# A change to a kernel

A Trainium2 kernel in Tile. Each change is traced through the code before it is run; then its result is given, and at the end why.

## The inputs

From the reference program:

~~~python
D_MODEL = 1024
BATCH = 1
SEQ = 1024
DEPTH = 2
GRID_W = 64
CTX_LEN = 256
N_MIXERS = 2
D_FF = 4 * D_MODEL
CONV_W = 3
ML_HEADS = 8
ML_DV = D_MODEL // ML_HEADS
ML_DQK = ML_DV // 2
ML_QK_COLS = 2 * ML_HEADS * ML_DQK
ML_QKV_COLS = ML_QK_COLS + ML_HEADS * ML_DV
ML_PROJ_COLS = ML_QKV_COLS + ML_HEADS * ML_DV
ML_CHUNK = 128
EPS = 1e-6
N_CONV_LAYERS = (DEPTH + N_MIXERS - 1) // N_MIXERS
N_MLSTM_LAYERS = DEPTH // N_MIXERS
kernel_name = 'hybrid_shortconv_mlstm_dit'
_drawn_inputs = setup_inputs
def setup_inputs(seed: int = 0) -> dict:
    key = jax.random.key(seed)
    ks = jax.random.split(key, 20)
    f32 = jnp.float32
    def nrm(k, shape, fan_in):
        return jax.random.normal(k, shape, f32) * (fan_in ** -0.5)
    x = jax.random.normal(ks[0], (BATCH, SEQ, D_MODEL), f32)
    c = jax.random.normal(ks[1], (BATCH, D_MODEL), f32)
    ctx = jax.random.normal(ks[2], (BATCH, CTX_LEN, D_MODEL), f32)
    c_ctx = jax.random.normal(ks[3], (D_MODEL,), f32)
    norm_w = 1.0 + 0.02 * jax.random.normal(ks[4], (DEPTH, 4, D_MODEL), f32)
    mod_w = nrm(ks[5], (DEPTH, D_MODEL, 6 * D_MODEL), D_MODEL)
    mod_b = 0.01 * jax.random.normal(ks[6], (DEPTH, 6 * D_MODEL), f32)
    mlp_w1 = nrm(ks[7], (DEPTH, D_MODEL, D_FF), D_MODEL)
    mlp_w2 = nrm(ks[8], (DEPTH, D_FF, D_MODEL), D_FF)
    conv_w_in = nrm(ks[9], (N_CONV_LAYERS, D_MODEL, 3 * D_MODEL), D_MODEL)
    conv_w = nrm(ks[10], (N_CONV_LAYERS, CONV_W, D_MODEL), CONV_W)
    conv_w_out = nrm(ks[11], (N_CONV_LAYERS, D_MODEL, D_MODEL), D_MODEL)
    ml_w_qkvo = nrm(ks[12], (N_MLSTM_LAYERS, D_MODEL, ML_PROJ_COLS), D_MODEL)
    ml_w_if = nrm(ks[13], (N_MLSTM_LAYERS, 2, D_MODEL, 2 * ML_HEADS), D_MODEL)
    ig_b = 0.1 * jax.random.normal(ks[14], (N_MLSTM_LAYERS, 2, ML_HEADS), f32)
    fg_b = jnp.linspace(3.0, 6.0, ML_HEADS, dtype=f32) + 0.1 * jax.random.normal(ks[15], (N_MLSTM_LAYERS, 2, ML_HEADS), f32)
    ml_b_if = jnp.concatenate([ig_b, fg_b], axis=-1)
    ml_norm_w = 1.0 + 0.02 * jax.random.normal(ks[16], (N_MLSTM_LAYERS, ML_HEADS * ML_DV), f32)
    ml_w_out = nrm(ks[17], (N_MLSTM_LAYERS, ML_HEADS * ML_DV, D_MODEL), ML_HEADS * ML_DV)
    return {'x': x, 'c': c, 'ctx': ctx, 'c_ctx': c_ctx, 'norm_w': norm_w, 'mod_w': mod_w, 'mod_b': mod_b,
            'mlp_w1': mlp_w1, 'mlp_w2': mlp_w2, 'conv_w_in': conv_w_in, 'conv_w': conv_w,
            'conv_w_out': conv_w_out, 'ml_w_qkvo': ml_w_qkvo, 'ml_w_if': ml_w_if, 'ml_b_if': ml_b_if,
            'ml_norm_w': ml_norm_w, 'ml_w_out': ml_w_out}
def setup_inputs(seed=0):
    import zlib
    import numpy as np
    out = dict(_drawn_inputs(seed))
    spreads = {}
    factors = {}
    for name, (base, spread) in spreads.items():
        noise = np.random.default_rng([zlib.crc32(name.encode()), seed]).standard_normal(out[name].shape)
        drawn = base * np.exp(spread * noise) if base else spread * noise
        out[name] = __import__('jax').numpy.asarray(drawn.astype(out[name].dtype))
    for name, factor in factors.items():
        out[name] = (out[name] * factor).astype(out[name].dtype)
    return out
~~~

## The kernel

This version passes the check below. Parts that the changes do not touch are left out, as marked.

~~~python
from contextlib import ExitStack
import concourse.bass as bass
import concourse.tile as tile
from concourse import mybir
from concourse.masks import make_identity
from concourse._compat import with_exitstack
F32 = mybir.dt.float32
F32R = mybir.dt.float32r
AF = mybir.ActivationFunctionType
ALU = mybir.AluOpType
PSUM = bass.MemoryType.PSUM
P = 128
D = 1024
KD = D // P
CTX = 256
SEQ = 1024
TOK = CTX + SEQ
NT = TOK // P
NCT = CTX // P
DFF = 4096
EPS = 1e-6
HEADS = 8
PASSES = ((0, 0), (0, 1), (1, 0))
C_NORM = 0
C_MODB = 64
C_CONV = 160
C_MLN = 184
C_C = 192
C_GB = 208
N_COLS = 209
# ... lines 31 to 50 left out
):
    nc = tc.nc
    pool = lambda name, **kw: tc.tile_pool(name=name, reuse_waits="tile", **kw)
    cpool = ctx.enter_context(pool("const", bufs=1))
    ident = cpool.tile([P, P], F32, name="ident")
    make_identity(nc, ident)
    cols = cpool.tile([P, N_COLS], F32, name="cols")
    nc.sync.dma_start(cols, cols_in)
    sel = cpool.tile([4, 2], F32, name="sel")
    nc.vector.tensor_add(sel, ident[0:4, 0:4:2], ident[0:4, 1:4:2])
    mhalf = cpool.tile([P, 8], F32, name="mhalf")
    nc.gpsimd.memset(mhalf, -0.5)
    AB = cpool.tile([P, 2, 2, 2, 2, 8], F32, name="AB")
    hold = {}
    def new_hT(es):
        hold["hT"] = es.enter_context(pool("hT", bufs=1, side="right")).tile([P, KD, 2, TOK], F32R, name="hT")
# ... lines 67 to 71 left out
    w_d = tc.dram_tile([2, HEADS, SEQ], F32, name="w_d")
# ... lines 73 to 76 left out
    ringA = ctx.enter_context(pool("ringA", bufs=1))
    small = ctx.enter_context(pool("small", bufs=4))
    acc = ctx.enter_context(pool("acc", bufs=6, space=PSUM))
    tp = ctx.enter_context(pool("tp", bufs=2, space=PSUM))
    NA = 8
    ring = {"n": 0, "slots": []}
    def set_ring(extra=None, n=0, first=0):
        ring["slots"] = [(ringA, i) for i in range(NA)] + [(extra, NA + i) for i in range(n)]
        ring["n"] = first
    def slot(shape):
        pl, i = ring["slots"][ring["n"] % len(ring["slots"])]
        ring["n"] += 1
        return pl.tile(shape, F32R, tag=f"w{i}", name=f"w{i}")
    def split(src, n):
        w = [slot([P, n]) for _ in range(2)]
        nc.scalar.copy(w[0], src)
        nc.vector.tensor_sub(w[1], src, w[0].bitcast(F32))
        return w
    def load_w(src, rp=rawp):
        n = src.shape[-1]
        raw = rp.tile([P, 1024], F32, tag="raw", name="raw")[:, 0:n]
        nc.sync.dma_start(raw, src)
        return split(raw, n)
    def piece(src):
        w = slot([P, 2, 512])
        nc.scalar.copy(w[:, 0], src)
        nc.vector.tensor_sub(w[:, 1], src, w[:, 0].bitcast(F32))
        return w
    def mm_feat(ps, w, t0, n):
        for k in range(KD):
            for i, (a, b) in enumerate(PASSES):
                nc.tensor.matmul(
                    ps,
                    w[a][:, k * P : (k + 1) * P],
                    hold["hT"][:, k, b, t0 : t0 + n],
                    start=(k == 0 and i == 0),
                    stop=(k == KD - 1 and i == 2),
                )
    sig = small.tile([P, 16], F32, tag="sig", name="sig", bufs=1)
    nc.scalar.activation(sig, cols[:, C_C : C_C + 16], AF.Sigmoid)
    sil = cpool.tile([P, 16], F32, name="sil")
    nc.vector.tensor_mul(sil, sig, cols[:, C_C : C_C + 16])
    c4 = cpool.tile([P, KD, 4], F32R, name="c4")
    sil4 = cpool.tile([P, KD, 4], F32, name="sil4")
    nc.gpsimd.memset(sil4, 0.0)
    DIRECT = (0, 1, 2, 3)
# ... lines 123 to 127 left out
    def mod_cols(l, p, src, nv, tp):
# ... lines 129 to 136 left out
        cc = small.tile([P, 2, 8], F32, tag="cc", name="cc", bufs=2)
# ... lines 138 to 141 left out
        g = small.tile([P, 2, 8], F32, tag="cc", name="g", bufs=2)
        nc.vector.tensor_mul(g[:, 0:nv], cc[:, 0:nv], nw)
        pt = tp.tile([P, 512], F32, tag="tp", name="pg")
        nc.tensor.transpose(pt[0 : 8 * nv, 0:P], g[:, 0:nv].rearrange("p v k -> p (v k)"), ident)
        gr = small.tile([16, P], F32, tag="gr", name="gr", bufs=1)
        nc.scalar.copy(gr[0 : 8 * nv], pt[0 : 8 * nv, 0:P])
        nc.sync.dma_start(gate_d[l, n, 0:nv].rearrange("v (k c) -> (v k) c", c=P), gr[0 : 8 * nv])
    def mod_chunk(kk, tp, P0, rps):
        srcs = [mod0[kk, :, h * 1024 : (h + 1) * 1024] for h in range(2)]
        ps = tp.tile([P, 512], F32, tag="tp", name="mod")
        if kk in DIRECT:
            ws = [rps[h].tile([P, 1024], F32, tag="raw", name="raw") for h in range(2)]
# ... lines 154 to 168 left out
        row = P0.tile([4, 256], F32, tag="row", name="row")
# ... lines 170 to 177 left out
        cc = small.tile([P, 2], F32, tag="cc0", name="cc0", bufs=2)
        nc.vector.tensor_add(cc, ps[:, 258:260], mb(1))
        nc.vector.scalar_tensor_tensor(AB[:, 0, 0, 0, :, kk], cc, 1.0, nw, ALU.add, ALU.mult)
    def mod_dve(l, p, tp, MD):
        nv = 2 if l == 0 or p < 2 else 1
        ac = [MD.tile([P, D], F32, tag=f"macc{v}", name="macc") for v in range(nv)]
        for k in range(KD):
            raw = MD.tile([P, D], F32, tag="mraw", name="mraw", bufs=2)
# ... lines 186 to 192 left out
        mc = small.tile([P, 2, 8], F32, tag="mc", name="mc", bufs=2)
        def column(v):
            for h in range(2):
                pt = tp.tile([P, 512], F32, tag="tp", name="pm")
                for k in range(4):
                    kk = 4 * h + k
                    nc.tensor.transpose(pt[:, k * P : (k + 1) * P], ac[v][:, kk * P : (kk + 1) * P], ident)
                nc.vector.reduce_sum(
                    mc[:, v, 4 * h : 4 * h + 4], pt.rearrange("p (k c) -> p k c", c=P), axis=mybir.AxisListType.X
                )
            if v == nv - 1:
                mod_cols(l, p, mc[:, 0:nv], nv, tp)
        return [lambda v=v: column(v) for v in range(nv)]
    def rstd_of(ss, n, scale=1.0 / D):
        r = small.tile([P, 8], F32, tag="rstd", name="rstd", bufs=8)
        nc.gpsimd.tensor_scalar(r[:, 0:n], ss, scale, EPS, ALU.mult, ALU.add)
        nc.gpsimd.tensor_tensor(r[:, 0:n], r[:, 0:n], mhalf[:, 0:n], ALU.pow)
        return r
    def unit(xt, xn, jk):
        ss = small.tile([P, 1], F32, tag="ss", name="ss")
        nc.scalar.activation(jk, xt, AF.Square, accum_out=ss)
        r = rstd_of(ss, 1)
        nc.vector.tensor_scalar(xn, xt, r[:, 0:1], None, ALU.mult)
    def pre_norm(xts, xns, junk, t, l, n, T, tp):
# ... lines 217 to 219 left out
        W = nt * P
# ... lines 221 to 223 left out
        def rest(tp=tp, tag="tp"):
            for k0 in range(0, KD, per):
                pt = tp.tile([P, 512], F32, tag=tag, name="pt")
                val = T.tile([P, per, W], F32, tag="val", name="val")
                for k in range(per):
                    for i, xn in enumerate(xns):
                        o = k * W + i * P
                        nc.tensor.transpose(pt[:, o : o + P], xn[:, (k0 + k) * P : (k0 + k + 1) * P], ident)
                for k in range(per):
                    nc.scalar.activation(
                        val[:, k],
                        pt[:, k * W : (k + 1) * W],
                        AF.Identity,
                        scale=AB[:, l, n, 0, v, k0 + k : k0 + k + 1],
                        bias=AB[:, l, n, 1, v, k0 + k : k0 + k + 1],
                    )
                hh = hold["hT"][:, k0 : k0 + per, :, T0 : T0 + W]
                nc.vector.tensor_copy(hh[:, :, 0], val)
                nc.vector.tensor_sub(hh[:, :, 1], val, hh[:, :, 0].bitcast(F32))
        return rest
    def post_norm(ys, xsrc, G, T, tt):
        xt = T.tile([P, D], F32, tag="xt", name="xt")
        nc.sync.dma_start(xt, xsrc)
        ss = small.tile([P, 2], F32, tag="ss2", name="ss2")
        for h in range(2):
            nc.scalar.activation(tt[:, h * 512 : (h + 1) * 512], ys[h], AF.Square, accum_out=ss[:, h : h + 1])
        s1 = small.tile([P, 1], F32, tag="ss", name="s1")
# ... lines 251 to 257 left out
    class Gates:
        def __init__(self, T, l, n):
            self.T, self.l, self.n, self.v = T, l, n, None
        def __call__(self, t):
            v = 1 if t < NCT else 0
            if v != self.v:
                self.v = v
                self.G = self.T.tile([P, D], F32, tag="G", name="G", bufs=1)
                nc.sync.dma_start(self.G, gate_d[self.l, self.n, v].partition_broadcast(P))
            return self.G
    PIECE = {1: 0, 2: 1, 4: 2, 5: 3, 6: 4, 7: 5, 3: 6}
    def sums(a11, a12, a21, a22, S):
        nc.vector.tensor_add(S[0], a21, a22)
        nc.vector.tensor_sub(S[1], S[0], a11)
        nc.vector.tensor_sub(S[2], a11, a21)
        nc.vector.tensor_sub(S[3], a12, S[1])
    def pre_norm2(xns, t, l, tp):
        v = 1 if t < NCT else 0
        def rest(A, c0, pl, tag, m):
            for k0 in range(0, 4, m):
                val, S = [pl.tile([P, 4, m, P], F32, tag=tag, name=nm) for nm in ("val2", "S2")]
                for kk in range(m):
                    pt = tp.tile([P, 512], F32, tag="tp", name="pt2")
                    for j in range(2):
                        k = k0 + kk + 4 * j
                        for i in range(2):
                            o = (2 * j + i) * P
                            nc.tensor.transpose(pt[:, o : o + P], xns[i][:, k * P : (k + 1) * P], ident)
                    for j in range(2):
                        k = k0 + kk + 4 * j
                        nc.scalar.activation(
                            val[:, 1:3, kk] if j else val[:, 0::3, kk],
                            pt[:, j * 256 : (j + 1) * 256].rearrange("p (i c) -> p i c", c=P),
                            AF.Identity,
                            scale=AB[:, l, 1, 0, v, k : k + 1],
                            bias=AB[:, l, 1, 1, v, k : k + 1],
                        )
                sums(val[:, 0], val[:, 1], val[:, 3], val[:, 2], [S[:, i] for i in range(4)])
                for src, i0, n in ((val, 0, 3), (S, 3, 4)):
                    d = A[:, i0 : i0 + n, :, k0 : k0 + m, c0 : c0 + P]
                    nc.scalar.copy(d[:, :, 0], src[:, 0:n])
                    nc.vector.tensor_sub(d[:, :, 1], src[:, 0:n], d[:, :, 0].bitcast(F32))
        return rest
    def out_proj(l, zsrc, held, wsrc, tiles, xsrc, xdst, T, X, Z, acc, tp, G, A, early):
        ws = [load_w(wsrc[k * P : (k + 1) * P, :]) for k in range(KD)]
        later, xns, left = None, [], []
        for t in tiles:
            zs = Z.tile([P, 2, KD, P], F32R, tag="zs", name="zs")
            last = held(t)
            nz = KD - len(last)
            zt = (Z if l else rawp).tile([P, nz * P if l else 1024], F32, tag="zt" if l else "raw", name="zt")
# ... lines 309 to 314 left out
            ps = [acc.tile([P, 512], F32, tag="acc", name=f"op{h}") for h in range(2)]
# ... lines 316 to 327 left out
            tt = X.tile([P, D], F32, tag="xn", name="tt", bufs=4)
# ... lines 329 to 331 left out
            ss = small.tile([P, 1], F32, tag="ss", name="ss")
# ... lines 333 to 345 left out
    NQ = DFF // P // 2
    def up_weights(l, q, M):
        raw = []
        for j in range(2):
            r = rawp.tile([P, 1024], F32, tag="raw", name="raw")
# ... lines 351 to 353 left out
        t2, t3 = [M.tile([P, 512], F32, tag="tw", name="tw", bufs=2) for _ in range(2)]
# ... lines 355 to 366 left out
    def up_group(l, q, w, A, n, c0, M, acc):
        def prod(ps, i, first):
            for k in range(4):
                for j, (a, b) in enumerate(PASSES):
                    nc.tensor.matmul(
                        ps,
                        w[i][:, a, k * P : (k + 1) * P],
                        A[:, PIECE[i], b, k, :],
                        start=(first and k == 0 and j == 0),
                        stop=(k == 3 and j == 2),
                        skip_group_check=not first,
                    )
        bank = lambda nm: acc.tile([P, 512], F32, tag="acc", name=nm)[:, 0:n]
        st = M.tile([P, 7, n], F32, tag="st7", name="st7")
        r11, r12, r22, c21, u2 = [st[:, i] for i in (0, 1, 2, 5, 6)]
        X, Y, Z, W = bank("psX"), bank("psY"), bank("psZ"), bank("psW")
        add = nc.vector.tensor_add
# ... lines 384 to 406 left out
    def down_sums(l, k, M):
        r = []
        for j in range(2):
            r.append(M.tile([P, 1024], F32, tag=f"rw{j}", name="rw", bufs=1))
            nc.sync.dma_start(r[j], w2[l, (2 * k + j) * P : (2 * k + j + 1) * P, :])
        (b11, b12), (b21, b22) = [(x[:, 0:512], x[:, 512:1024]) for x in r]
        t3 = M.tile([P, 512], F32, tag="tw", name="t3", bufs=2)
# ... lines 414 to 420 left out
        nc.sync.dma_start(t_d[l, k, :, 0:2], r[1].rearrange("p (a b) -> p a b", a=2))
    def mlp_up(l, As, sX, left, acc):
        (A0, n0), (A1, n1) = As
        with pool("M0", bufs=1, side="right") as M:
# ... lines 425 to 438 left out
    def mlp_down(l, pairs, xsrc, finish, T, H, Y, acc, G):
        NP = len(pairs)
        quarter = lambda nm: Y.tile([P, NP, 512], F32, name=nm)
        p1, u2, u4, c22 = quarter("p1"), quarter("u2"), quarter("u4"), quarter("c22")
        def w_piece(i, k):
            row = lambda j: w2[l, (2 * k + j) * P : (2 * k + j + 1) * P, :]
            src = {1: row(0)[:, 0:512], 2: row(1)[:, 0:512], 3: row(1)[:, 512:1024]}
            r = rawp.tile([P, 1024], F32, tag="raw", name="raw2")[:, 0:512]
            nc.sync.dma_start(r, src[i] if i in src else t_d[l, k, :, {4: 0, 6: 1, 5: 2, 7: 3}[i]])
            return piece(r)
        def h_piece(src, shape):
            n = shape[0] * (shape[1] if len(shape) > 1 else 1)
            r = H.tile([P, NP * P], F32, tag="hr", name="hr", bufs=3)[:, 0:n]
            h = H.tile([P, 2, NP * P], F32R, tag="hp", name="hp", bufs=4)[:, :, 0:n]
            dst = r if len(shape) == 1 else r.rearrange("p (k c) -> p k c", c=P)
            nc.sync.dma_start(dst, src)
            nc.scalar.copy(h[:, 0], r)
            nc.vector.tensor_sub(h[:, 1], r, h[:, 0].bitcast(F32))
            return h
        def mm(ps, h, o, w, first, last):
            for j, (a, b) in enumerate(PASSES):
                nc.tensor.matmul(
                    ps, h[:, a, o : o + P], w[:, b], start=(first and j == 0), stop=(last and j == 2)
                )
        add = nc.vector.tensor_add
# ... lines 464 to 481 left out
        def done(t, ys):
            tt = T.tile([P, D], F32, tag="tmp", name="tt")
            xt = post_norm(ys, xsrc(t), G(t), T, tt)
            nxt = finish(t, xt, tt)
            if nxt is not None:
                rests.append(nxt)
        def step():
            if rests:
                rests.pop(0)()
            elif todo:
                todo.pop(0)()
        todo, rests = [], []
        for i in (1, 6, 5, 7, 4, 2, 3):
            ps = [acc.tile([P, 512], F32, tag="acc", name="psd") for _ in pairs]
# ... lines 496 to 521 left out
    def tok(a):
        return lambda t: a[t * P : (t + 1) * P, :]
    def src0(t):
        return cx[t * P : (t + 1) * P, :] if t < NCT else x[(t - NCT) * P : (t - NCT + 1) * P, :]
    GROUPS = ((0, 256), (256, 512), (768, 512))
    all_tiles = list(range(NT))
# ... lines 528 to 530 left out
    T = sT.enter_context(pool("T0", bufs=2, side="right"))
    with ExitStack() as s0:
# ... lines 533 to 535 left out
        zlast = sB.enter_context(pool("zlast", bufs=1)).tile([P, TOK], F32, name="zlast")
        sC = ExitStack()
        C = sC.enter_context(pool("conv", bufs=2))
        def conv_c(psc, n):
            c = C.tile([P, 512], F32, tag="c", name="c")
            nc.scalar.copy(c[:, 0:n], psc[:, 0:n])
            return c
        def conv_y(psu, c, m, t0, n):
            cw = [cols[:, C_CONV + j * 8 + m : C_CONV + j * 8 + m + 1] for j in range(3)]
            u = C.tile([P, 512], F32, tag="u", name="u", bufs=1)
            nc.vector.tensor_mul(u[:, 0:n], psu[:, 0:n], c[:, 0:n])
            y = C.tile([P, 512], F32, tag="y", name="y")
# ... lines 548 to 558 left out
        def conv_z(psb, y, m, t0, n):
            z = zlast[:, t0 : t0 + n] if m == KD - 1 else C.tile([P, 512], F32, tag="z", name="z")[:, 0:n]
            nc.vector.tensor_mul(z, psb[:, 0:n], y[:, 0:n])
            if m < KD - 1:
                nc.sync.dma_start(zd[m, :, t0 : t0 + n], z)
        def conv_mm(w, t0, n, name):
            ps = acc.tile([P, 512], F32, tag="acc", name=name)
            mm_feat(ps[:, 0:n], w, t0, n)
            return ps
        with pool("P0", bufs=2) as P0:
            junk = P0.tile([P, D], mybir.dt.bfloat16, tag="junk", name="junk", bufs=1)
            xt0 = []
            def fetch(tiles):
                for t in tiles:
                    tag, bufs = (("xt", 2), ("xt", 2), ("tmp", 3), ("tmp", 3), ("tmp", 3), ("G", 1))[t % 6]
                    xt = T.tile([P, D], F32, tag=tag, name="xt0", bufs=bufs)
                    nc.sync.dma_start(xt, src0(t))
                    xt0.append(xt)
            def modulated(kk):
                pt = tp.tile([P, 512], F32, tag="tp", name="pt0")
                for t in range(4):
                    nc.tensor.transpose(pt[:, t * P : (t + 1) * P], xt0[t][:, kk * P : (kk + 1) * P], ident)
                val = T.tile([P, 512], F32, tag="val", name="val0")
# ... lines 582 to 593 left out
            ps0 = [[acc.tile([P, 512], F32, tag="acc", name=f"ps0{g}{i}") for i in range(3)] for g in range(2)]
            def conv_k(k):
                for g in range(2):
                    for j in range(3):
                        for i, (a, b) in enumerate(PASSES):
                            nc.tensor.matmul(
                                ps0[g][j][:, 0:256],
                                ws[j][a][:, k * P : (k + 1) * P],
                                hold["hT"][:, k, b, g * 256 : (g + 1) * 256],
                                start=(k == 0 and i == 0),
                                stop=(k == KD - 1 and i == 2),
                            )
# ... lines 606 to 647 left out
            def tick():
                if state["slot"] >= state["due"]:
                    if state["done"]:
                        state["done"].pop(0)()
                    if mods and not state["done"]:
                        state["due"] += 4 if mods[0][0] == 1 and mods[0][1] > 1 else 7
                        state["done"] = mod_dve(*mods.pop(0), tp, MD)
                state["slot"] += 1
# ... lines 656 to 667 left out
        A0 = sA.enter_context(pool("A0", bufs=1, side="right")).tile([P, 7, 2, 4, 384], F32R, name="A0")
        sX, sT = ExitStack(), ExitStack()
        X = sX.enter_context(pool("X", bufs=2, side="right"))
        T = sT.enter_context(pool("T", bufs=3, side="right"))
# ... lines 672 to 680 left out
        with pool("A1", bufs=1) as pA1:
            A1 = pA1.tile([P, 7, 2, 4, 256], F32R, name="A1")
# ... lines 683 to 686 left out
    T = sT.enter_context(pool("T1", bufs=2, side="right"))
    with pool("H", bufs=1) as H, pool("Y", bufs=1, side="right") as Y:
        def finish(t, xt, tt):
            if t >= NCT:
                nc.sync.dma_start(tok(xd[1])(t), xt)
            return pre_norm([xt], [tt], [tt], t, 1, 0, T, tp)
# ... lines 693 to 696 left out
    PG = ((0, 256), (256, 384), (640, 384), (1024, 256))
    R = 40
    HP = 1500
# ... lines 700 to 702 left out
    sgp = sG.enter_context(pool("sg", bufs=2))
    with ExitStack() as s1:
        K1 = s1.enter_context(pool("K1", bufs=1))
        pr = s1.enter_context(pool("pair", bufs=2))
        acol = K1.tile([P, 8, 2, 8], F32, name="acol")
        wkcol = K1.tile([P, NT, 2, 8], F32, name="wkcol")
        flcol = K1.tile([P, 8, 2, 8], F32, name="flcol")
        adb = K1.tile([P, HEADS, NT], F32, name="adb")
        mask = K1.tile([P, 2, P], F32, name="mask")
        lower, upper = slice(0, 64), slice(64, P)
        qz = K1.tile([P, 2, SEQ], F32, name="qz")
# ... lines 714 to 716 left out
        NEG = -1e30
        nc.gpsimd.affine_select(mask[:, 0], mask[:, 0], pattern=[[1, P]], compare_op=ALU.is_ge, fill=NEG, base=0, channel_multiplier=-1)
        nc.gpsimd.affine_select(mask[:, 1], mask[:, 1], pattern=[[-1, P]], compare_op=ALU.is_ge, fill=NEG, base=0, channel_multiplier=1)
        zall = pr.tile([P, TOK], F32, tag="V", name="zall")
        gcol = pr.tile([P, NT, 4, 32], F32, tag="kT", name="gcol")
        nc.gpsimd.memset(gcol, 0.0)
        GP = 288
        def gate_rows():
            for i in range(0, NT, 4):
                n = min(4, NT - i)
                pt = acc.tile([P, 512], F32, tag="acc", name="ptz")
                for t in range(i, i + n):
                    nc.tensor.transpose(
                        pt[:, (t - i) * P : (t - i + 1) * P], gcol[:, t].rearrange("p g c -> p (g c)"), ident
                    )
                nc.scalar.activation(
                    zall[:, i * P : (i + n) * P], pt[:, 0 : n * P], AF.Identity, bias=cols[:, C_GB : C_GB + 1]
                )
        class Pair:
            def __init__(self, j):
                self.j = j
                self.kT = pr.tile([P, TOK], F32, tag="kT", name="kT")
                self.V = pr.tile([P, NT, 2, 129], F32, tag="V", name="V")
                nc.gpsimd.memset(self.V[:, :, :, 128:129], 1.0)
                self.g, self.per = (GP, 3) if j == 0 else (256, 4)
                with tc.high_priority(offset=HP if j == 0 else 0):
                    self.w = load_w(wk[j])
                    n = self.per * self.g
                    src = wvg if j == 0 else wv[j - 1]
                    self.wv = [load_w(src[:, i : min(i + n, KD * self.g)]) for i in range(0, KD * self.g, n)]
            def k(self, groups, ps_pool=tp, tag="tp"):
                for t0, n in groups:
                    ps = ps_pool.tile([P, 512], F32, tag=tag, name="psk")
                    mm_feat(ps[:, 0:n], self.w, t0, n)
                    nc.scalar.copy(self.kT[:, t0 : t0 + n], ps[:, 0:n])
            def v(self, tiles):
                for t in tiles:
                    ps = tp.tile([P, 512], F32, tag="tp", name="psv")
                    for k in range(KD):
                        for i, (a_, b_) in enumerate(PASSES):
                            nc.tensor.matmul(
                                ps[:, 0 : self.g],
                                hold["hT"][:, k, a_, t * P : (t + 1) * P],
                                self.wv[k // self.per][b_][:, k % self.per * self.g : (k % self.per + 1) * self.g],
                                start=(k == 0 and i == 0),
                                stop=(k == KD - 1 and i == 2),
                            )
                    nc.scalar.copy(self.V[:, t, :, 0:128], ps[:, 0:256].rearrange("p (h v) -> p h v", h=2))
                    if self.g > 256:
                        nc.scalar.copy(gcol[:, t, :, 0:8], ps[:, 256:GP].rearrange("p (g c) -> p g c", g=4))
            def q(self, groups):
                w = load_w(wq[self.j])
                for t0, n in groups:
                    ps = tp.tile([P, 512], F32, tag="tp", name="psq")
                    mm_feat(ps[:, 0:n], w, t0, n)
                    for hh, r in enumerate((lower, upper)):
                        nc.scalar.activation(
                            qz[r, hh, t0 - CTX : t0 - CTX + n], ps[r, 0:n], AF.Identity, scale=0.125
                        )
        XG = ((256, 512), (768, 512))
        pair = Pair(0)
        pair.k(PG[0:2], acc, "acc")
        pair.v([0, 1, 2, 3, 4, 5, 7, 9])
        for f in pend:
            f(acc, "acc")
        pair.v([6, 8])
        gate_rows()
        pair.k(PG[2:])
        sT.close()
        with pool("gates", bufs=1, side="right") as gp:
            lf = gp.tile([R, TOK], F32, name="lf")
            nc.sync.dma_start(lf, zall[64 : 64 + R])
            l1 = gp.tile([R, TOK], F32, name="l1")
            nc.scalar.activation(l1, lf, AF.Abs)
# ... lines 791 to 793 left out
            msk = gp.tile([R, TOK], F32, name="msk")
# ... lines 795 to 797 left out
            b = gp.tile([R, TOK], F32, name="b")
            m = gp.tile([R, TOK], F32, name="m")
# ... lines 800 to 810 left out
            a = gp.tile([R, TOK], F32, name="a")
            nc.vector.tensor_sub(a, zall[0:R], b)
            M_ = gp.tile([R, TOK], F32, name="M_")
            nc.vector.tensor_sub(M_, m, b)
            ml = gp.tile([R, NT], F32, name="ml")
            mp = gp.tile([R, NT], F32, name="mp")
            ad = gp.tile([R, NT], F32, name="ad")
            adst = gp.tile([R, NT], F32, name="adst")
# ... lines 819 to 840 left out
            for d, f in ((0, f0), (1, f1)):
                nc.sync.dma_start(ad_d[d], adst[f])
                nc.sync.dma_start(adb[d * 64 : d * 64 + 64], ad_d[d].partition_broadcast(64))
                nc.sync.dma_start(nm_d[d], M_[f, CTX:])
                nc.sync.dma_start(w_d[d], wi[f])
            ring["n"] += 2
            pair.q(XG)
            nxt = Pair(1)
            nxt.k(GROUPS)
            for src, dst, c0 in ((wkr, wkcol, 0), (a, acol, NCT), (m, flcol, NCT)):
                pt = acc.tile([P, 512], F32, tag="acc", name="ptg")
                for c in range(c0, NT):
                    nc.tensor.transpose(
                        pt[:, (c - c0) * R : (c - c0 + 1) * R], src[:, c * P : (c + 1) * P], ident[0:R, 0:R]
                    )
# ... lines 856 to 858 left out
        hp = s1.enter_context(pool("head", bufs=2, side="right"))
        sts = [hp.tile([P, NT, 2, 129], F32, name=f"st{i}", bufs=1) for i in range(2)]
        for t in sts:
            nc.gpsimd.memset(t[upper, :, 0], 0.0)
            nc.gpsimd.memset(t[lower, :, 1], 0.0)
        def states(pair):
            j = pair.j
            for c in range(NT):
                pk = acc.tile([P, 512], F32, tag="acc", name="pk")
                nc.tensor.transpose(pk[:, 0:P], pair.kT[:, c * P : (c + 1) * P], ident)
                kk = hp.tile([P, 2, 2, 64], F32, tag="kk", name="kk")
                for hh in range(2):
                    nc.vector.tensor_mul(
                        kk[:, hh],
                        pk[:, hh * 64 : hh * 64 + 64].unsqueeze(1).broadcast_to([P, 2, 64]),
                        wkcol[:, c, :, 2 * j + hh].unsqueeze(2).broadcast_to([P, 2, 64]),
                    )
                sb = 1 - c if c < NCT else NT + 1 - c
                for hh in range(2):
                    o = 128 + hh * 129
                    nc.tensor.matmul(
                        pk[:, o : o + 129], kk[:, hh].rearrange("p d q -> p (d q)"), pair.V[:, c, hh],
                        start=True, stop=True,
                    )
                    nc.scalar.copy(sts[hh][lower, c, 0], pk[lower, o : o + 129])
                    nc.vector.tensor_copy(sts[hh][upper, sb, 1], pk[upper, o : o + 129])
            for hh in range(2):
                h = 2 * j + hh
                for s_ in range(1, NT - 1):
                    nc.vector.scalar_tensor_tensor(
                        sts[hh][:, s_], sts[hh][:, s_ - 1], adb[:, h, s_ : s_ + 1], sts[hh][:, s_], ALU.mult, ALU.add
                    )
        def attend(pair, hh):
            h = 2 * pair.j + hh
            kT, V, st = pair.kT, pair.V, sts[hh]
            qw = hp.tile([P, SEQ], F32, tag="qw", name="qw")
            for d, r in enumerate((lower, upper)):
                nc.sync.dma_start(qw[r], w_d[d, h].partition_broadcast(64))
                nc.vector.tensor_mul(qw[r], qw[r], qz[hh * 64 : hh * 64 + 64, hh])
            if pair.j < HEADS // 2 - 1:
                hb = hp.tile([P, 8, P], F32, tag="hb", name="hb")
            else:
                hb = pr.tile([P, 8, P], F32, tag="V" if hh else "kT", name="hb")
            ssq = small.tile([P, 8], F32, tag="ssq", name="ssq", bufs=4)
            Dm = {}
            def front(c):
                if c % 2 == 0:
                    D2 = hp.tile([P, 2, 2 * P], F32, tag="Dm", name="Dm")
                    nc.sync.dma_start(D2, nm_d[:, h, c * P : (c + 2) * P].partition_broadcast(P))
                    for d in range(2):
                        nc.vector.tensor_add(
                            ch(D2[:, d]), ch(D2[:, d]), mask[:, d].unsqueeze(1).broadcast_to([P, 2, P])
                        )
                    Dm[c], Dm[c + 1] = D2[:, :, 0:P], D2[:, :, P : 2 * P]
                Dc = Dm[c]
                for d in range(2):
                    nc.scalar.activation(Dc[:, d], Dc[:, d], AF.Exp, bias=acol[:, c, d, h : h + 1])
                po = acc.tile([P, 512], F32, tag="acc", name="po")
                g = c + NCT
                nc.tensor.matmul(
                    po[:, 0:P], kT[:, g * P : (g + 1) * P], qz[:, hh, c * P : (c + 1) * P], start=True, stop=True
                )
                pm = hp.tile([P, 2, P], F32, tag="pm", name="pm")
                nc.vector.tensor_mul(pm, po[:, 0:P].unsqueeze(1).broadcast_to([P, 2, P]), Dc)
                return po, pm
            def back(c, po, pm):
                g = c + NCT
                o = po[:, 128:386].rearrange("p (d v) -> p d v", d=2)
                steps = (g - 1, NT - g)
                for d in range(2):
                    nc.tensor.matmul(o[:, d], pm[:, d], V[:, g, hh], start=True, stop=False)
                    nc.tensor.matmul(
                        o[:, d], qw[:, c * P : (c + 1) * P], st[:, steps[d], d], start=False, stop=True
                    )
                dn = small.tile([P, 2], F32, tag="dn", name="dn")
                nc.scalar.activation(dn, o[:, :, 128], AF.Abs)
                nc.vector.tensor_max(dn, dn, flcol[:, c, :, h])
                nc.vector.reciprocal(dn, dn)
                h1 = hp.tile([P, P], F32, tag="h1", name="h1")
                nc.scalar.activation(h1, o[:, 0, 0:P], AF.Identity, scale=dn[:, 0:1])
                nc.vector.scalar_tensor_tensor(hb[:, c], o[:, 1, 0:P], dn[:, 1:2], h1, ALU.mult, ALU.add)
                nc.scalar.activation(h1, hb[:, c], AF.Square, accum_out=ssq[:, c : c + 1])
            nxt_ = front(0)
            for c in range(8):
                cur = nxt_
                if c < 7:
                    nxt_ = front(c + 1)
                back(c, *cur)
            def out_gate():
                r = rstd_of(ssq, 8, 1.0 / P)
                for i in range(0, 8, 4):
                    nc.vector.tensor_mul(
                        hb[:, i : i + 4], hb[:, i : i + 4], r[:, i : i + 4].unsqueeze(2).broadcast_to([P, 4, P])
                    )
                w = load_w(wo[h])
                sg = sgp.tile([P, SEQ], F32, tag="sg", name="sg")
                for t0, n in XG:
                    ps = tp.tile([P, 512], F32, tag="tp", name="pso")
                    mm_feat(ps, w, t0, n)
                    nc.scalar.activation(sg[:, t0 - CTX : t0 - CTX + n], ps, AF.Sigmoid)
                return sg
            def read_out(sg):
                for i in range(2):
                    pt = acc.tile([P, 512], F32, tag="acc", name="pth")
                    for c in range(4):
                        nc.tensor.transpose(pt[:, c * P : (c + 1) * P], hb[:, 4 * i + c], ident)
                    sl = slice(i * 512, (i + 1) * 512)
                    nc.vector.scalar_tensor_tensor(
                        sg[:, sl], pt, cols[:, C_MLN + h : C_MLN + h + 1], sg[:, sl], ALU.mult, ALU.mult
                    )
                if h < HEADS - 2:
                    nc.sync.dma_start(gd[h], sg)
            return out_gate, read_out
        fin = []
        for j in range(HEADS // 2):
            if j:
                pair = nxt if j == 1 else Pair(j)
                if j > 1:
                    pair.k(GROUPS)
                pair.v(all_tiles)
                pair.q(XG)
            if j < HEADS // 2 - 1:
                for og, ro in fin:
                    ro(og())
                fin = []
            states(pair)
            fin += [attend(pair, hh) for hh in range(2)]
        for og, ro in fin[:2]:
            ro(og())
        fin = fin[2:]
        sgs = [og() for og, _ in fin]
        for (_, ro), sg in zip(fin, sgs):
            ro(sg)
    sH.close()
    sA, sX, sT = ExitStack(), ExitStack(), ExitStack()
    A0 = sA.enter_context(pool("A2", bufs=1, side="right")).tile([P, 7, 2, 4, 256], F32R, name="A2")
    X = sX.enter_context(pool("X2", bufs=2, side="right"))
    T = sT.enter_context(pool("T2", bufs=3, side="right"))
# ... lines 997 to 1006 left out
    with pool("A3", bufs=1) as pA1:
        A1 = pA1.tile([P, 7, 2, 4, 256], F32R, name="A3")
# ... lines 1009 to 1011 left out
        def finish2(t, xt, tt):
            for h in range(2):
                sl = slice(h * 512, (h + 1) * 512)
                nc.sync.dma_start(out[(t - NCT) * P : (t - NCT + 1) * P, sl], xt[:, sl])
# ... lines 1016 to 1061 left out
def kernel(**inputs):
# ... lines 1063 to 1069 left out
    for name, a in lay_out(inputs).items():
        a = _np.ascontiguousarray(a)
        arrays[f"in_{name}_dram"] = a
        args[name] = nc.dram_tensor(f"in_{name}_dram", a.shape, _mybir.dt.from_np(a.dtype), kind="ExternalInput").ap()
    out = nc.dram_tensor("out_0_dram", (SEQ, D), F32, kind="ExternalOutput").ap()
# ... lines 1075 to 1079 left out
~~~

## The check

Each version is built for the chip and then run in the instruction-level simulator with its race detector on. The run must end, and the outputs must be finite and agree with the reference within bounds. A version can fail by a data race, a semaphore race, a deadlock, NaN or inf, wrong values, a read of memory that it has not written, or a refusal by the build. The simulator fills memory that was never written with NaN and refuses most reads of bytes that still belong to an earlier tile. Tile gives a tile its slot at its first write; tiles of one tag take their slots in the order in which the code first writes them, while other ready work may be reordered; a deadlock over slots is found when the kernel is built.

## Change 1, to the kernel above

~~~diff
--- before.py
+++ after.py
@@ -745,12 +745,13 @@
                     src = wvg if j == 0 else wv[j - 1]
                     self.wv = [load_w(src[:, i : min(i + n, KD * self.g)]) for i in range(0, KD * self.g, n)]
             def k(self, groups, ps_pool=tp, tag="tp"):
-                for t0, n in groups:
+                def unit(t0, n):
                     ps = ps_pool.tile([P, 512], F32, tag=tag, name="psk")
                     mm_feat(ps[:, 0:n], self.w, t0, n)
                     nc.scalar.copy(self.kT[:, t0 : t0 + n], ps[:, 0:n])
+                return [lambda g=g: unit(*g) for g in groups]
             def v(self, tiles):
-                for t in tiles:
+                def unit(t):
                     ps = tp.tile([P, 512], F32, tag="tp", name="psv")
                     for k in range(KD):
                         for i, (a_, b_) in enumerate(PASSES):
@@ -764,24 +765,39 @@
                     nc.scalar.copy(self.V[:, t, :, 0:128], ps[:, 0:256].rearrange("p (h v) -> p h v", h=2))
                     if self.g > 256:
                         nc.scalar.copy(gcol[:, t, :, 0:8], ps[:, 256:GP].rearrange("p (g c) -> p g c", g=4))
-            def q(self, groups):
-                w = load_w(wq[self.j])
-                for t0, n in groups:
+                return [lambda t=t: unit(t) for t in tiles]
+            def q(self):
+                w = {}
+                def unit(t0, n):
+                    if not w:
+                        w[0] = load_w(wq[self.j])
                     ps = tp.tile([P, 512], F32, tag="tp", name="psq")
-                    mm_feat(ps[:, 0:n], w, t0, n)
+                    mm_feat(ps[:, 0:n], w[0], t0, n)
                     for hh, r in enumerate((lower, upper)):
                         nc.scalar.activation(
                             qz[r, hh, t0 - CTX : t0 - CTX + n], ps[r, 0:n], AF.Identity, scale=0.125
                         )
+                return [lambda g=g: unit(*g) for g in XG]
+        def run(units):
+            for u in units:
+                u()
+        class Spread:
+            def __init__(self, units, steps):
+                self.units, self.n, self.steps, self.done, self.i = units, len(units), steps, 0, 0
+            def __call__(self):
+                self.i += 1
+                while self.done * self.steps < self.i * self.n and self.done < self.n:
+                    self.units[self.done]()
+                    self.done += 1
         XG = ((256, 512), (768, 512))
         pair = Pair(0)
-        pair.k(PG[0:2], acc, "acc")
-        pair.v([0, 1, 2, 3, 4, 5, 7, 9])
+        run(pair.k(PG[0:2], acc, "acc"))
+        run(pair.v([0, 1, 2, 3, 4, 5, 7, 9]))
         for f in pend:
             f(acc, "acc")
-        pair.v([6, 8])
+        run(pair.v([6, 8]))
         gate_rows()
-        pair.k(PG[2:])
+        run(pair.k(PG[2:]))
         sT.close()
         with pool("gates", bufs=1, side="right") as gp:
             lf = gp.tile([R, TOK], F32, name="lf")
@@ -844,9 +860,9 @@
                 nc.sync.dma_start(nm_d[d], M_[f, CTX:])
                 nc.sync.dma_start(w_d[d], wi[f])
             ring["n"] += 2
-            pair.q(XG)
+            run(pair.q())
             nxt = Pair(1)
-            nxt.k(GROUPS)
+            run(nxt.k(GROUPS))
             for src, dst, c0 in ((wkr, wkcol, 0), (a, acol, NCT), (m, flcol, NCT)):
                 pt = acc.tile([P, 512], F32, tag="acc", name="ptg")
                 for c in range(c0, NT):
@@ -861,7 +877,7 @@
         for t in sts:
             nc.gpsimd.memset(t[upper, :, 0], 0.0)
             nc.gpsimd.memset(t[lower, :, 1], 0.0)
-        def states(pair):
+        def states(pair, step):
             j = pair.j
             for c in range(NT):
                 pk = acc.tile([P, 512], F32, tag="acc", name="pk")
@@ -874,6 +890,7 @@
                         wkcol[:, c, :, 2 * j + hh].unsqueeze(2).broadcast_to([P, 2, 64]),
                     )
                 sb = 1 - c if c < NCT else NT + 1 - c
+                step()
                 for hh in range(2):
                     o = 128 + hh * 129
                     nc.tensor.matmul(
@@ -888,20 +905,21 @@
                     nc.vector.scalar_tensor_tensor(
                         sts[hh][:, s_], sts[hh][:, s_ - 1], adb[:, h, s_ : s_ + 1], sts[hh][:, s_], ALU.mult, ALU.add
                     )
-        def attend(pair, hh):
-            h = 2 * pair.j + hh
-            kT, V, st = pair.kT, pair.V, sts[hh]
-            qw = hp.tile([P, SEQ], F32, tag="qw", name="qw")
-            for d, r in enumerate((lower, upper)):
-                nc.sync.dma_start(qw[r], w_d[d, h].partition_broadcast(64))
-                nc.vector.tensor_mul(qw[r], qw[r], qz[hh * 64 : hh * 64 + 64, hh])
-            if pair.j < HEADS // 2 - 1:
-                hb = hp.tile([P, 8, P], F32, tag="hb", name="hb")
-            else:
-                hb = pr.tile([P, 8, P], F32, tag="V" if hh else "kT", name="hb")
-            ssq = small.tile([P, 8], F32, tag="ssq", name="ssq", bufs=4)
-            Dm = {}
-            def front(c):
+        class Head:
+            def __init__(self, pair, hh):
+                self.pair, self.hh, self.h = pair, hh, 2 * pair.j + hh
+                self.qw = hp.tile([P, SEQ], F32, tag="qw", name="qw")
+                for d, r in enumerate((lower, upper)):
+                    nc.sync.dma_start(self.qw[r], w_d[d, self.h].partition_broadcast(64))
+                    nc.vector.tensor_mul(self.qw[r], self.qw[r], qz[hh * 64 : hh * 64 + 64, hh])
+                if pair.j < HEADS // 2 - 1:
+                    self.hb = hp.tile([P, 8, P], F32, tag="hb", name="hb")
+                else:
+                    self.hb = pr.tile([P, 8, P], F32, tag="V" if hh else "kT", name="hb")
+                self.ssq = small.tile([P, 8], F32, tag="ssq", name="ssq", bufs=4)
+                self.Dm = {}
+            def front(self, c):
+                h = self.h
                 if c % 2 == 0:
                     D2 = hp.tile([P, 2, 2 * P], F32, tag="Dm", name="Dm")
                     nc.sync.dma_start(D2, nm_d[:, h, c * P : (c + 2) * P].partition_broadcast(P))
@@ -909,55 +927,63 @@
                         nc.vector.tensor_add(
                             ch(D2[:, d]), ch(D2[:, d]), mask[:, d].unsqueeze(1).broadcast_to([P, 2, P])
                         )
-                    Dm[c], Dm[c + 1] = D2[:, :, 0:P], D2[:, :, P : 2 * P]
-                Dc = Dm[c]
+                    self.Dm[c], self.Dm[c + 1] = D2[:, :, 0:P], D2[:, :, P : 2 * P]
+                Dc = self.Dm[c]
                 for d in range(2):
                     nc.scalar.activation(Dc[:, d], Dc[:, d], AF.Exp, bias=acol[:, c, d, h : h + 1])
                 po = acc.tile([P, 512], F32, tag="acc", name="po")
                 g = c + NCT
                 nc.tensor.matmul(
-                    po[:, 0:P], kT[:, g * P : (g + 1) * P], qz[:, hh, c * P : (c + 1) * P], start=True, stop=True
+                    po[:, 0:P], self.pair.kT[:, g * P : (g + 1) * P], qz[:, self.hh, c * P : (c + 1) * P],
+                    start=True, stop=True,
                 )
                 pm = hp.tile([P, 2, P], F32, tag="pm", name="pm")
                 nc.vector.tensor_mul(pm, po[:, 0:P].unsqueeze(1).broadcast_to([P, 2, P]), Dc)
                 return po, pm
-            def back(c, po, pm):
+            def back(self, c, po, pm):
                 g = c + NCT
                 o = po[:, 128:386].rearrange("p (d v) -> p d v", d=2)
                 steps = (g - 1, NT - g)
                 for d in range(2):
-                    nc.tensor.matmul(o[:, d], pm[:, d], V[:, g, hh], start=True, stop=False)
+                    nc.tensor.matmul(o[:, d], pm[:, d], self.pair.V[:, g, self.hh], start=True, stop=False)
                     nc.tensor.matmul(
-                        o[:, d], qw[:, c * P : (c + 1) * P], st[:, steps[d], d], start=False, stop=True
+                        o[:, d], self.qw[:, c * P : (c + 1) * P], sts[self.hh][:, steps[d], d], start=False, stop=True
                     )
                 dn = small.tile([P, 2], F32, tag="dn", name="dn")
                 nc.scalar.activation(dn, o[:, :, 128], AF.Abs)
-                nc.vector.tensor_max(dn, dn, flcol[:, c, :, h])
+                nc.vector.tensor_max(dn, dn, flcol[:, c, :, self.h])
                 nc.vector.reciprocal(dn, dn)
                 h1 = hp.tile([P, P], F32, tag="h1", name="h1")
                 nc.scalar.activation(h1, o[:, 0, 0:P], AF.Identity, scale=dn[:, 0:1])
-                nc.vector.scalar_tensor_tensor(hb[:, c], o[:, 1, 0:P], dn[:, 1:2], h1, ALU.mult, ALU.add)
-                nc.scalar.activation(h1, hb[:, c], AF.Square, accum_out=ssq[:, c : c + 1])
-            nxt_ = front(0)
-            for c in range(8):
-                cur = nxt_
-                if c < 7:
-                    nxt_ = front(c + 1)
-                back(c, *cur)
-            def out_gate():
-                r = rstd_of(ssq, 8, 1.0 / P)
+                nc.vector.scalar_tensor_tensor(self.hb[:, c], o[:, 1, 0:P], dn[:, 1:2], h1, ALU.mult, ALU.add)
+                nc.scalar.activation(h1, self.hb[:, c], AF.Square, accum_out=self.ssq[:, c : c + 1])
+            def out_gate(self):
+                def unit(i):
+                    if i == 0:
+                        self.wo = load_w(wo[self.h])
+                        self.sg = sgp.tile([P, SEQ], F32, tag="sg", name="sg")
+                    if i % 2 == 0:
+                        self.po = tp.tile([P, 512], F32, tag="tp", name="pso")
+                    t0 = CTX + i // 2 * 512
+                    for k in range(i % 2 * 4, i % 2 * 4 + 4):
+                        for n, (a, b) in enumerate(PASSES):
+                            nc.tensor.matmul(
+                                self.po,
+                                self.wo[a][:, k * P : (k + 1) * P],
+                                hold["hT"][:, k, b, t0 : t0 + 512],
+                                start=(k == 0 and n == 0),
+                                stop=(k == KD - 1 and n == 2),
+                            )
+                    if i % 2:
+                        nc.scalar.activation(self.sg[:, t0 - CTX : t0 - CTX + 512], self.po, AF.Sigmoid)
+                return [lambda i=i: unit(i) for i in range(4)]
+            def read_out(self):
+                hb, sg, h = self.hb, self.sg, self.h
+                r = rstd_of(self.ssq, 8, 1.0 / P)
                 for i in range(0, 8, 4):
                     nc.vector.tensor_mul(
                         hb[:, i : i + 4], hb[:, i : i + 4], r[:, i : i + 4].unsqueeze(2).broadcast_to([P, 4, P])
                     )
-                w = load_w(wo[h])
-                sg = sgp.tile([P, SEQ], F32, tag="sg", name="sg")
-                for t0, n in XG:
-                    ps = tp.tile([P, 512], F32, tag="tp", name="pso")
-                    mm_feat(ps, w, t0, n)
-                    nc.scalar.activation(sg[:, t0 - CTX : t0 - CTX + n], ps, AF.Sigmoid)
-                return sg
-            def read_out(sg):
                 for i in range(2):
                     pt = acc.tile([P, 512], F32, tag="acc", name="pth")
                     for c in range(4):
@@ -968,27 +994,36 @@
                     )
                 if h < HEADS - 2:
                     nc.sync.dma_start(gd[h], sg)
-            return out_gate, read_out
-        fin = []
-        for j in range(HEADS // 2):
-            if j:
-                pair = nxt if j == 1 else Pair(j)
-                if j > 1:
-                    pair.k(GROUPS)
-                pair.v(all_tiles)
-                pair.q(XG)
-            if j < HEADS // 2 - 1:
-                for og, ro in fin:
-                    ro(og())
-                fin = []
-            states(pair)
-            fin += [attend(pair, hh) for hh in range(2)]
-        for og, ro in fin[:2]:
-            ro(og())
-        fin = fin[2:]
-        sgs = [og() for og, _ in fin]
-        for (_, ro), sg in zip(fin, sgs):
-            ro(sg)
+        def attend(pair, heads, step):
+            items = [(h, c) for h in heads for c in range(8)]
+            nxt_ = heads[0].front(0)
+            for i, (hd, c) in enumerate(items):
+                cur = nxt_
+                if i + 1 < len(items):
+                    nxt_ = items[i + 1][0].front(items[i + 1][1])
+                step()
+                hd.back(c, *cur)
+        NPR = HEADS // 2
+        rest = lambda heads: [u for hd in heads for u in hd.out_gate() + [hd.read_out]]
+        heads, old = [], []
+        for j in range(NPR):
+            if j == 0:
+                units = nxt.v(all_tiles) + nxt.q()
+                states(pair, Spread(units[0:3], NT))
+                units = units[3:]
+            else:
+                pair, old = nxt, heads
+                states(pair, Spread(rest(old if j < NPR - 1 else old[0:1]), NT))
+                if j < NPR - 1:
+                    nxt = Pair(j + 1)
+                    units = nxt.k(GROUPS) + nxt.v(all_tiles) + nxt.q()
+            heads = [Head(pair, hh) for hh in range(2)]
+            if j == NPR - 1:
+                units = rest(old[1:2]) + heads[0].out_gate() + heads[1].out_gate()
+            attend(pair, heads, Spread(units, 16))
+        for hd in heads:
+            hd.read_out()
+        sgs = [hd.sg for hd in heads]
     sH.close()
     sA, sX, sT = ExitStack(), ExitStack(), ExitStack()
     A0 = sA.enter_context(pool("A2", bufs=1, side="right")).tile([P, 7, 2, 4, 256], F32R, name="A2")
~~~

### Trace

1. Hunks in order.
- `Pair.k`, `Pair.v`, `Pair.q` now return lists of closures (tags `tp`, `acc`, `kT`, `V`, `qz`). `q` loads `wq` in its first unit.
- `run` and `Spread` are new Python helpers.
- The prologue calls become `run(...)`, and `XG` moves inside `q`.
- `states` takes `step`, called between the `kk` products and the `pk` matmuls.
- `attend` and its closures become `Head`, with both heads of a pair built before the fused 16-item loop (`qw`, `hb`, `ssq`, `Dm`).
- `out_gate` becomes four units that hold `self.po` (tag `tp`) across two calls. `rstd_of` and the `hb` scaling move to `read_out`.
- The driver loop is rewritten with `units`, `old`, `heads`; `sgs` is taken from `hd.sg`.

2. Names. The new inner `unit` functions are local to their methods, so the outer `unit(xt, xn, jk)` is not rebound. `w = {}` is changed only by `w[0] = ...`, so it stays a closure variable. Lambdas bind `g=g`, `t=t`, `i=i`. `XG` is assigned before `run(pair.q())` calls `q`. `hd.read_out` is a bound method without arguments. `pair` in `attend` is unused. `self.sg` and `self.wo` are set at `i == 0`, ahead of units 1 to 3 and of `read_out`. Every new name has a writer.

3. `Spread` counts. The unit numbered `done` runs once `done * steps < i * n`. For 3 units over 10 steps the calls are i=1, 4, 7. For `rest(old)`, 10 units over 10 steps run one per step. At i = steps the condition holds for every `done < n`, so each list is drained. `states` makes exactly NT=10 calls and `attend` makes 16, so no unit is lost.

4. `qz` is a single buffer. Can the next pair's `q` overwrite columns that this pair's `front` still needs? For j=0, 7 v and 2 q units remain, so n=9. The first q unit has done=7: 112 < 9i gives i=13. By then `front` of item 13 (head 1, c=5) is issued. Items 14 and 15 read columns 768:1024, while the unit writes `qz[r, hh, 0:512]`. The second has done=8: 128 < 9i gives i=15, after `front` of item 15. It writes 512:1024 with no `front` left.

5. The same for j=1 and 2: 3 k + 10 v + 2 q = 15 units. The first q unit: 208 < 15i gives i=14, leaving item 15, which reads 896:1024; the write is 0:512. The second: 224 < 15i gives i=15, again after the last `front`. The other readers of `qz` are the `tensor_mul` lines in `Head.__init__`, and both heads are built before `attend`. Program order is right, and Tile derives the write-after-read waits from it. The zero halves are still untouched, as only `qz[lower, 0]` and `qz[upper, 1]` are written.

6. Ring of weights. Lines that may call `set_ring` here are left out; with the eight base slots, name Pair(0)'s first slot 0. Pair(0) takes 2 for `w` and 6 for `wv`. After `ring["n"] += 2`, q0 takes 2,3; Pair(1) takes 4,5 and 6,7,0,1; q1 takes 2,3 after q0 is finished. At j=1, wo[0] takes 4,5 (k of pair 1 done) and wo[1] takes 6,7 (v of pair 1 done). Pair(2) takes 0,1 and 2,3,4,5: q1 and wo[0] are already read. q2 takes 6,7.

7. Ring continued. wo[2] takes 0,1; wo[3] 2,3; Pair(3) 4,5 and 6,7,0,1; q3 2,3; then wo[4] 4,5, wo[5] 6,7, wo[6] 0,1, wo[7] 2,3. Each old owner has its last matmul earlier in the code. At most six slots are live at once, so a larger ring would also be safe. No slot cycle arises.

8. `kT` and `V`, two slots each. Pair(j+1) is built after `attend` of pair j-1, whose `self.pair.kT` and `V` reads are therefore earlier. Pair(1)'s `V` takes the slot of `zall`, whose reads lie before. In the last round `hb` uses tags `kT` and `V` and gets pair 2's slots, while pair 3 keeps its own.

9. `hb` and `ssq`. The tag `hb` has 2 slots. Heads of pair 1 first write them in `back` of `attend`, and `states` of pair 1 has already run both old `read_out`s. At j=3 only `old[0:1]` is read out in `states`; `old[1]` is read out among 13 units of `attend`. Its `hb` lies in `hp`, and the new ones lie in `pr`, so no reuse occurs. `ssq` has 4 slots: two old, two new.

10. `sg` has 2 slots. The order is h0 to h7 alternating. At j=3: h5's `out_gate`, h5's `read_out` with its `gd` store, then h6, then h7. h7 needs h5's slot, which is released by then; h6 needs h4's, finished in `states`. h6 and h7 remain for `sgs`, in a pool outside `s1`.

11. `qw` and `Dm`. Two `qw` tiles are needed at once and hp has bufs=2; the next pair's heads start after all 16 `back` calls. `D2` is read only in `front` (the `pm` product), so the third `D2` waits only on earlier fronts, also across the head change at item 8. `pm` has at most two live: current and next.

12. PSUM. Could the half-finished `self.po` block `tp` or lose its sum? Between units i=0 and 1 no other `tp` tile is taken: `states` uses `acc`, and the unit lists keep the four gate units adjacent. The Trainium skill's PSUM page says `first_mm` clears bits only in its own bank and quadrants. The interleaved matmuls go to other banks, and `start` is set only at k=0, n=0. The sum thus spans k 0..3 then 4..7 correctly, with `stop` at k=7, n=2.

13. `acc`, six slots. In `attend`: po(i), po(i+1), two `pth`; in `states`: pk, two `pth`. At most four are wanted. In `pk` the step falls between complete, non-accumulating writes; columns 0:128 were read by `kk` before. In `po` the two `o[:, d]` groups still run one after the other, so one start does not hit an open sum.

14. Arithmetic of the moved parts. `t0 = CTX + i // 2 * 512` gives 256, 256, 768, 768, storing `sg` columns 0:512 and 512:1024. The product with `PASSES` equals `mm_feat`. `rstd_of(self.ssq, 8, 1.0 / P)` now follows all eight `back` calls of the head in every round: old heads are read in the next round, the last two after `attend`. `sts` is rewritten only by the next `states`, after the last `back`. Operands keep their engines and memories, and no new on-chip tile is added.

15. Weighing. The riskiest new access is the next pair's `qz[r, hh, t0 - CTX : ...]` write among the current pair's fronts. It is closed by `nxt_ = items[i + 1][0].front(...)` standing before `step()`, with the q units at steps 13 or 14 and 15. The remaining risk is the hidden ring setup and the later lines that use `sgs`. The forecast is that the version passes.

Verdict before the run: it passes the check (chance of passing: 90 in 100).

### Result

The version passed the check. It also gave the right result on a Trainium2 chip.

## Why change 1 passed

A near version deadlocked:

~~~text
DeadlockException: Deadlock detected!
Tile w0_13895 (needed by I-13897, InstTensorCopy from kernel.py::92) is waiting for a slot of tag 'w0' (without tag= or offset=, a tile's tag is its name) of pool 'ringA' (bufs=1); all of that tag's slots are held by w0_13740.
Tile w2_14668 (needed by I-14670, InstTensorCopy from kernel.py::92) is waiting for a slot of tag 'w2' (without tag= or offset=, a tile's tag is its name) of pool 'ringA' (bufs=1); all of that tag's slots are held by w2_13746.
[cut]
~~~

From that version to this one:

~~~diff
--- before.py
+++ after.py
@@ -1009,19 +1009,17 @@
         for j in range(NPR):
             if j == 0:
-                between, ahead = nxt.v([0, 1, 2]), nxt.v(all_tiles[3:]) + nxt.q()
+                units = nxt.v(all_tiles) + nxt.q()
+                states(pair, Spread(units[0:3], NT))
+                units = units[3:]
             else:
                 pair, old = nxt, heads
+                states(pair, Spread(rest(old if j < NPR - 1 else old[0:1]), NT))
                 if j < NPR - 1:
-                    between = rest(old)
                     nxt = Pair(j + 1)
-                    ahead = nxt.k(GROUPS) + nxt.v(all_tiles) + nxt.q()
-                else:
-                    between = rest(old[0:1])
-                    ahead = None
-            states(pair, Spread(between, NT))
+                    units = nxt.k(GROUPS) + nxt.v(all_tiles) + nxt.q()
             heads = [Head(pair, hh) for hh in range(2)]
-            if ahead is None:
-                ahead = rest(old[1:2]) + heads[0].out_gate() + heads[1].out_gate()
-            attend(pair, heads, Spread(ahead, 16))
+            if j == NPR - 1:
+                units = rest(old[1:2]) + heads[0].out_gate() + heads[1].out_gate()
+            attend(pair, heads, Spread(units, 16))
         for hd in heads:
             hd.read_out()
~~~

It holds because each `load_w` finds slots whose earlier readers already stand before it in the code. The place most easily broken is the position of `nxt = Pair(j + 1)` relative to the gate loads.

`Pair(j + 1)` loads at once: 2 slots for `self.w` and 4 for `self.wv`, six of the eight base slots. Here it follows `states(pair, Spread(rest(...), NT))`. Both `wo` loads and their matmuls are therefore already issued, and `k` and `v` read the six slots before `load_w(wq[self.j])` asks for more.

In the near version `nxt = Pair(j + 1)` stood before `states`. On an eight-slot ring Pair(2) holds six and the first `wo` load takes the last two. The second `wo` load wants the slots of Pair(2)'s `self.w`, whose readers are `k` units run only in `attend`. That fits `w0_13895` waiting for `w0_13740`; `w2_14668`, held by `w2_13746`, is likely the later `wq` load waiting for `wv[0]`. The message does not name the loads.

The `k` units likely cannot move ahead: their `psk` tiles share tag `tp` with the earlier `pso` tiles.

The rule comes from the check's text and the message: first writes within a tag keep code order, and a slot cycle is found at build.

The trace in hindsight. Steps 6 and 7 decided it by walking the ring through all four pairs; step 15 ranked the `qz` write as riskiest, though the near version broke on the ring.

Step 7 is false: "At most six slots are live at once". Pair(0) holds eight: 2 for `w` and 6 for three `wv` loads, with `w` still read by `pair.k(PG[2:])`. Six is right only for later pairs. Step 1 is false: "`XG` moves inside `q`"; its assignment stays outside, only its use moves.

Step 6 rested on left-out ring setup and chose its own numbering. The pass settles that doubt and the one about later lines using `sgs`, for this version.

To carry over. When a change reorders weight loads that share a slot ring, list the loads in code order and check that the last reader of each slot's previous tile stands before the load that reuses it, counting loads made eagerly in a constructor.
